# A change to a kernel

A Trainium2 kernel in Tile. Each change is traced through the code before it is run; then its result is given, and at the end why.

## The inputs

From the reference program:

~~~python
D_MODEL = 1024
BATCH = 1
SEQ = 512
DEPTH = 2
CTX_LEN = 256
GRID_W = 64
N_MOD = 6
RMS_EPS = 1e-6
NEG_INF = -1e30
D_POOL = D_MODEL // 2
POOL_WINDOWS = (2, 4, 8, 16)
D_POOL_GROUP = D_POOL // len(POOL_WINDOWS)
NA_HEAD_DIM = 64
D_NA = D_MODEL - D_POOL
NA_HEADS = D_NA // NA_HEAD_DIM
WIN_R = 8
WIN_C = 16
D_IN_EVEN = D_POOL + 3 * D_NA
RW_HEAD = 64
RW_HEADS = D_MODEL // RW_HEAD
DECAY_LORA = 64
AAA_LORA = 64
GATE_LORA = 128
GN_EPS = 64e-5
D_FF = 4 * D_MODEL
DEPTH_2 = 1
MLA_HEADS = 8
MLA_NOPE = 64
MLA_ROPE = 32
MLA_V = 64
MLA_Q_LORA = 512
MLA_KV_LORA = 256
DIL_HEADS = 8
DIL_HEAD_DIM = 64
DIL_PATTERNS = ((128, 1), (512, 4), (2048, 16))
DIL_WIDTH = DIL_HEADS * DIL_HEAD_DIM
MIX_WIDTH = MLA_HEADS * MLA_V + DIL_WIDTH
IN_COLS = MLA_Q_LORA + MLA_KV_LORA + MLA_ROPE + 3 * DIL_WIDTH
D_FF_2 = 2816
CONV_WIDTH = 3
ROPE_THETA = 10000.0
EPS = 1e-6
Q_BLOCK = 128
NEG_INF_2 = -1e30
_drawn_inputs = setup_inputs
def setup_inputs(seed=0):
    out = dict(first_inputs(seed))
    for name, value in second_inputs(seed + 1).items():
        if name != "x":
            out[name + "_2"] = value
    return out
def setup_inputs(seed=0):
    import zlib
    import numpy as np
    out = dict(_drawn_inputs(seed))
    spreads = {}
    factors = {'ev_rpb': 8.0,
     'rw_w1': 8.0,
     'rw_w2': 8.0,
     'rw_a0': 4.463,
     'rw_a1': 5.624,
     'rw_a2': 5.61,
     'rw_kk': 3.672,
     'rw_lnb': 8.0,
     'b_ada_2': 3.474,
     'g_mix_norm_2': 8.0,
     'g_q_lat_2': 8.0,
     'g_kv_lat_2': 8.0,
     'g_mla_q_nope_2': 8.0,
     'g_mla_q_pe_2': 8.0,
     'g_mla_k_nope_2': 8.0,
     'g_mla_k_pe_2': 8.0,
     'g_dil_q_2': 8.0,
     'g_dil_k_2': 8.0,
     'g_ffn_norm_2': 4.488,
     'b_conv_2': 8.0}
    for name, (base, spread) in spreads.items():
        noise = np.random.default_rng([zlib.crc32(name.encode()), seed]).standard_normal(out[name].shape)
        drawn = base * np.exp(spread * noise) if base else spread * noise
        out[name] = jnp.asarray(drawn.astype(out[name].dtype))
    for name, factor in factors.items():
        out[name] = (out[name] * factor).astype(out[name].dtype)
    return out
~~~

## The kernel

This version passes the check below. Parts that the changes do not touch are left out, as marked.

~~~python
import itertools
import math
from contextlib import ExitStack
import numpy as np
import concourse.bass as bass
import concourse.tile as tile
from concourse import mybir
F32 = mybir.dt.float32
F32R = mybir.dt.float32r
BF16 = mybir.dt.bfloat16
I32 = mybir.dt.int32
AF = mybir.ActivationFunctionType
ALU = mybir.AluOpType
AX = mybir.AxisListType
PSUM = bass.MemoryType.PSUM
DRAM = bass.MemoryType.DRAM
NX, NC_, D = 512, 256, 1024
NT = NX + NC_
NEG = -1e30
WSTART = (0, 8, 24, 32)
CH = 64
# ... lines 22 to 46 left out
NCOLS = _cols_layout()
CST = {}
def _consts():
    parts = {}
# ... lines 51 to 60 left out
        tt = np.arange(64)
# ... lines 62 to 71 left out
    strict = (s[:, None] < s[None, :]).astype(float)
    incl = (s[:, None] <= s[None, :]).astype(float)
    blk = np.concatenate([strict, incl], 1)
# ... lines 75 to 82 left out
    cols = []
# ... lines 84 to 103 left out
def prep(inp):
# ... lines 105 to 108 left out
    cols = np.zeros((128, NCOLS), np.float32)
    def put(name, arr):
        o, n = COLS[name]
        assert arr.shape == (128, n), (name, arr.shape)
        cols[:, o:o + n] = arr
# ... lines 114 to 132 left out
    one = np.ones(64, np.float32)
# ... lines 134 to 173 left out
    a["pos"] = np.ascontiguousarray(g["positions_2"].reshape(4, 128).T)
    return a
class Split:
    def __init__(self, pool, groups, tag="h", kb=8):
        self.t = {}
        for g, v, n, o in groups:
            self.t[g] = [pool.tile([128, kb, n], F32R, name=f"{tag}_{g}{p}", tag=f"{tag}_{g}{p}") for p in ("hi", "lo")]
    def tok(self, part, g):
# ... lines 182 to 187 stand in the diff
        nc = self.nc
        self.pools, self.side = [], {}
# ... lines 190 to 213 stand in the diff
        self.side[q] = side
        return q
    def const(self, name):
        o, n = CST[name]
        t = self.cp.tile([128, n], F32, name="c_" + name)
        self.nc.sync.dma_start(t, self.p.i["cst"][:, o:o + n])
        return t
    def late(self):
        nc = self.nc
# ... lines 223 to 452 stand in the diff
        self.stages = stages
        self.side = None
    def tap(self, name, ap):
        if self.dbg is not None and name in self.dbg:
            self.nc.sync.dma_start(self.dbg[name], ap)
    def col(self, name, j=0, n=1):
        o, k = COLS[name]
        return self.cols[:, o + j:o + j + n]
    def cst(self, name):
        o, n = CST[name]
        return self.cstt[:, o:o + n]
    def pt(self, tag, shape=(128, 512)):
        return self.psp[tag].tile(list(shape), F32, name=tag, tag=tag)
    def wload(self, src, n, queue=None):
# ... lines 467 to 469 left out
    def wsplit(self, src, n=2048, eng=None):
# ... lines 471 to 477 left out
    def mm3(self, out, lhs, rhs, first=True, last=True):
        mm = self.nc.tensor.matmul
        mm(out, lhs[0], rhs[0], start=first, stop=False)
        mm(out, lhs[0], rhs[1], start=False, stop=False)
        return mm(out, lhs[1], rhs[0], start=False, stop=last)
# ... lines 483 to 485 left out
    def rsqrt_small(self, v, n, g="", sqrt=True):
        nc = self.nc
        i = self.small.tile([128, n], I32, name="rs_r", tag=f"rs_r{g}")
        t = self.small.tile([128, n], F32, name="rs_t", tag=f"rs_t{g}")
        r = i.bitcast(F32)
        if sqrt:
            nc.scalar.activation(t, v, AF.Sqrt)
            nc.vector.reciprocal(r, t)
        else:
            nc.vector.tensor_scalar(i, v.bitcast(I32), -0.5, float(0x5F3759DF), ALU.mult, ALU.add)
        for _ in range(1 if sqrt else 3):
            nc.vector.scalar_tensor_tensor(t, r, -0.5, r, ALU.mult, ALU.mult)
            nc.vector.tensor_tensor(t, t, v, ALU.mult)
            nc.vector.scalar_tensor_tensor(r, t, 1.5, r, ALU.add, ALU.mult)
        return r
    def bcast(self, r, n, bc=None, ng=1, rb=None):
        nc = self.nc
        nt = n // 128
        rb = rb or self.tmp.tile([128, 4, 128], F32, name="rb", tag="t")
        nc.vector.tensor_copy(rb[:, :nt, :].rearrange("p t (g k) -> p t g k", g=ng),
                              r.rearrange("p (t g) -> p t g", g=ng).unsqueeze(3).to_broadcast([128, nt, ng, 128 // ng]))
        bc = self.pt("st") if bc is None else bc
        for tt in range(nt):
            nc.tensor.matmul(bc[:, tt * 128:(tt + 1) * 128], rb[:, tt, :], self.cst("ident"), start=True, stop=True)
        return bc
# ... lines 511 to 519 left out
        ps = self.pt(f"s{g}")
# ... lines 521 to 524 left out
                nc.tensor.matmul(ps[:, :256], self.cst("one").to_broadcast([128, 128]), sq, start=i == 0, stop=i == len(blocks) - 1)
# ... lines 526 to 539 left out
        for tt in range(2):
            nc.tensor.transpose(ps[:, 256 + tt * 128:384 + tt * 128], acc[:, tt * 128:(tt + 1) * 128], self.cst("ident"))
# ... lines 542 to 545 left out
        return self.bcast(r, 256, ps, rb=self.gt(g).rearrange("p (t k) -> p t k", t=2))
    def modulate(self, blocks, g, bc, acol, scol, hi, lo, f32=None):
# ... lines 548 to 559 left out
    def residual(self, xs, ys, g, bc, gcol, pool=False):
# ... lines 561 to 568 left out
        last = None
# ... lines 570 to 605 left out
        ps = self.pt(self.adatag)
        for v in range(nv):
            for m in range(2):
                nc.tensor.transpose(ps[:, (m * nv + v) * 128:(m * nv + v + 1) * 128], acc[v][:, m * 128:(m + 1) * 128], self.cst("ident"))
# ... lines 610 to 639 left out
        sums = {}
# ... lines 641 to 663 left out
            self.small = E(tc.tile_pool(name="small", bufs=3))
# ... lines 665 to 669 left out
            self.cols = c.tile([128, NCOLS], F32, name="cols")
            nc.sync.dma_start(self.cols, self.i["cols"])
            n = sum(CST["inve"])
            self.cstt = c.tile([128, n], F32, name="cst")
# ... lines 674 to 685 left out
        self.xp = self.tc.alloc_tile_pool(name=self.uniq("xp"), bufs=1, side="right")
# ... lines 687 to 693 left out
    def psum_swap(self, old, **bufs):
        for t in reversed(old):
            self.psp.pop(t).release()
        for t, b in bufs.items():
            self.psp[t] = self.tc.alloc_tile_pool(name="ps_" + t, bufs=b, space=PSUM)
# ... lines 699 to 709 left out
        _, v, n, o = g
# ... lines 711 to 792 left out
        def finish(g):
            gi, v = fine.index(g), g[1]
            if g[0] not in h:
                h[g[0]] = Split(act, [q for q in groups if q[0] == g[0]])
            hs = h[g[0]]
            self.modulate(self.stream(g), gi, bcs.pop(g), lambda i: A2[:, i, v:v + 1],
                          lambda i: self.mod[layer][:, 24 + i, v:v + 1], hs.tok(0, g), hs.tok(1, g))
# ... lines 800 to 868 left out
    def even_mixer(self, act, ap, kv, h):
        tc, nc = self.tc, self.nc
        vd = self.dram.tile([NX, 512], F32, name="v_rows")
# ... lines 872 to 895 left out
        self.side = self.ada_vec("ada0", "adab0", self.vecs01(), range(8, 20), self.mod[0])
        with ExitStack() as ctx:
            E = ctx.enter_context
            p1 = E(tc.tile_pool(name="ev1", bufs=2))
            p2 = E(tc.tile_pool(name="ev2", bufs=2))
# ... lines 901 to 964 left out
    def pool_group(self, p2, gi, ps, n, o, poolw, po):
        nc = self.nc
        W = n + 16
# ... lines 968 to 971 left out
        cur, s0, s1, h = up, 0, W, 0
# ... lines 973 to 984 left out
        ps = self.pt("st")
        nc.tensor.matmul(ps[:, :n], poolw[:, gi * 128:(gi + 1) * 128], t[:, :n], start=True, stop=True)
        nc.scalar.activation(po[:, gi, o:o + n], ps[:, :n], AF.Copy, scale=self.col("psc", gi))
    def attend(self, p2, qt, b, qP, kT, vd, vctx, chi, clo):
        nc = self.nc
        O = self.pt("st")
# ... lines 991 to 995 left out
        for hb in range(4):
# ... lines 997 to 1024 left out
            bi = self.pv(p2, O[:, hb * 128:(hb + 1) * 128], es, [[v[:, h * 64:(h + 1) * 64] for v in vs] for h in (hb * 2, hb * 2 + 1)])
# ... lines 1026 to 1030 left out
        if b is None:
            o = NX + qt * 128
            dst = lambda t: t[:, :, o:o + 128]
            src = O.rearrange("p (k t) -> p k t", k=4)
        else:
            dst = lambda t: t[:, :, :NX].rearrange("p k (r b c) -> p k r b c", r=8, b=4)[:, :, :, b, :]
            src = O.rearrange("p (k r c) -> p k r c", k=4, r=8)
        self.split_sb(dst(chi), dst(clo), src)
    def pv(self, pool, out, es, vs):
# ... lines 1040 to 1042 left out
        for e in es:
            pt = self.pt("b")
            for i in range(n):
                nc.tensor.transpose(pt[:, i * 128:(i + 1) * 128], e[:, i * 128:(i + 1) * 128], self.cst("ident"))
            pT = pool.tile([128, 512], F32, name="pT", tag="pT", bufs=3)
            nc.any.tensor_copy(pT[:, :n * 128], pt[:, :n * 128])
            pTs.append(pT)
        for i in range(n):
            for hh in range(2):
                bi = nc.tensor.matmul(out[hh * 64:(hh + 1) * 64], vs[hh][i], pTs[hh][:, i * 128:(i + 1) * 128], start=i == 0, stop=i == n - 1)
        return bi
    def layer1(self, bcs):
        tc, nc = self.tc, self.nc
        dt = lambda n, shape: self.dram.tile(shape, F32, name=n)
        self.kd, self.kkd = dt("kd", [8, 128, NT]), dt("kkd", [8, 128, NT])
        self.rd, self.vd = dt("rd", [8, 128, NX]), dt("vd", [D, NX])
        self.vt = dt("vt", [2, NT, D])
        self.zd, self.gd = dt("zd", [D, NX]), dt("gd", [D, NX])
        self.sd, self.td = dt("sd", [8, 2, 128, NT]), dt("td", [8, 2, 128, NT])
# ... lines 1062 to 1093 stand in the diff
        self.xp = tc.alloc_tile_pool(name="xp", bufs=1)
        self.x = self.xp.tile([128, 8, NX], F32, name="x")
        nc.sync.dma_start(self.x, xd)
        y = self.y = self.xp.tile([128, 8, NX], F32, name="y")
        gr = (("x", 0, NX, 0),)
        for g, _, n, o in self.halves(gr):
            for m in range(8):
                ps = self.pt("mm")
                for k in range(early, 8):
                    nc.tensor.matmul(ps[:, :n], wcol(m, k), z[:, k, o:o + n], start=k == early, stop=k == 7)
                nc.vector.tensor_tensor(y[:, m, o:o + n], ps[:, :n], yp[:, m, o:o + n], ALU.add)
        wop.release()
        scan.release("right")
        self.wpools(self.wctx)
        with ExitStack() as ctx:
            E = ctx.enter_context
# ... lines 1110 to 1118 left out
    def features(self, A1, bcs, xd):
# ... lines 1120 to 1122 left out
        mp, p2, hp, xxp = pool("l1m", 1), pool("l1f", 2), pool("l1h", 1), pool("l1x", 1)
# ... lines 1124 to 1134 left out
        parts = (("c", 0, NC_), ("x", 0, 255), ("x", 255, 257))
        for gi, (g, (_, o, n)) in enumerate(zip(self.halves(self.groups()), parts)):
# ... lines 1137 to 1149 left out
        self.tmp = pool("tmp", 3)
        self.psum(mm=4, st=3, a=1)
# ... lines 1152 to 1162 left out
        both, xo = self.groups(), (("x", 0, NX, 0),)
# ... lines 1164 to 1205 left out
        pss = [(self.pt("mm"), self.pt("mm")) for _ in both_lora]
        for part in parts:
# ... lines 1208 to 1210 left out
        for (_, _, func), ps in zip(both_lora, pss):
# ... lines 1212 to 1216 left out
        ps = self.pt("mm")
# ... lines 1218 to 1223 left out
        first = lambda j, wname, groups: (self.wsplit(self.i[wname][0]), mix(j, groups))
# ... lines 1225 to 1240 left out
        def evac_k(b, pss):
# ... lines 1242 to 1247 left out
                sq = self.tmp.tile([128, 512], F32, name="sq", tag="t")
# ... lines 1249 to 1255 left out
            for o, n in ((0, NC_), (NC_, NX)):
                bc = self.bcast(r[:, o // 64:(o + n) // 64], n, ng=2)
# ... lines 1258 to 1269 left out
        def values(first):
            w, act = first
            later = lambda: None
            for u in range(4):
                if u:
                    w = self.wsplit(self.i["wv"][u])
                cs = slice(u * 256, (u + 1) * 256)
                pairs = ((NX, 0), (0, NC_), (256, NC_ + 256))
                pss = [self.pt("mm") for _ in pairs]
# ... lines 1279 to 1285 left out
                for ps, (o, r0) in zip(pss, pairs):
# ... lines 1287 to 1290 left out
                    vt = p2.tile([128, NT], F32, name="vt", tag="kblk")[:, :512]
# ... lines 1292 to 1294 left out
                    if o < NX:
                        raw.append(p2.tile([128, NT], F32, name="vraw", tag="rev")[:, :512])
                        nc.scalar.copy(raw[-1], ps)
                later()
                def later(u=u, cs=cs, raw=raw, vts=vts):
                    for r0, vt in vts:
# ... lines 1301 to 1304 left out
                        for k in range(2):
                            r1 = (NC_ if r0 < NC_ else NT + NC_) - (r0 + k * 128 + 128)
                            nc.sync.dma_start(self.vt[1, r1:r1 + 128, cs], t[:, k * 256:(k + 1) * 256])
                    for m in range(2):
                        ps = self.pt("v")
                        for tt in range(4):
                            nc.tensor.transpose(ps[:, tt * 128:(tt + 1) * 128], raw[tt // 2][:, tt % 2 * 256 + m * 128:tt % 2 * 256 + (m + 1) * 128],
                                                self.cst("ident"))
                        t = p2.tile([128, NT], F32, name="vblk", tag="kkblk")[:, :NX]
                        nc.scalar.copy(t, ps)
                        nc.sync.dma_start(self.vd[u * 256 + m * 128:u * 256 + (m + 1) * 128, :], t)
            later()
        wv = first(3, "wv", both)
        for q in (self.tmp, lp, self.wrp, xxp, hp):
            q.release()
# ... lines 1320 to 1326 stand in the diff
        return scan
    def dense(self, ps, n, w, stride, off, act, o=0):
        hi, lo = act
        k1 = hi.shape[1]
        for k in range(k1):
            s = slice(k * stride + off, k * stride + off + 128)
            self.mm3(ps[:, :n], (w[0][:, s], w[1][:, s]), (hi[:, k, o:o + n], lo[:, k, o:o + n]), k == 0, k == k1 - 1)
    def rope_tables(self, p, t1):
# ... lines 1335 to 1339 left out
        nc.sync.dma_start(gn, self.i["grope"].to_broadcast([128, 192]))
# ... lines 1341 to 1348 left out
        rest = 2 * math.pi
# ... lines 1350 to 1361 left out
        for name, o, c0, half in (("qd", 0, 0, 32), ("kd", 64, 0, 32), ("q", 128, 32, 16), ("k", 160, 32, 16)):
# ... lines 1363 to 1374 left out
    def head_sums(self, t2, x, v):
        nc = self.nc
        _, h, c = x.shape
        sq = t2.tile([128, 512], F32, name="sq", tag="sq")[:, :h * c].rearrange("p (h c) -> p h c", h=h)
        nc.scalar.activation(sq, x, AF.Square)
        nc.vector.tensor_reduce(v, sq, AX.X, ALU.add)
    def rope(self, t2, x, tabs, dst):
        nc = self.nc
        sh = list(x.shape)
        half = sh[-1] // 2
# ... lines 1385 to 1393 left out
    def stage2(self, bcs):
# ... lines 1395 to 1397 left out
        with ExitStack() as ctx:
# ... lines 1399 to 1403 left out
            p1 = ctx1.enter_context(tc.tile_pool(name="s2a1", bufs=1))
            qlh, qll = p1.tile([128, 4, NX], F32R, name="qlh"), p1.tile([128, 4, NX], F32R, name="qll")
            kvh, kvl = p1.tile([128, 2, NX], F32R, name="kvh"), p1.tile([128, 2, NX], F32R, name="kvl")
            kt = p1.tile([128, 4, 32], F32, name="kt")
            sc = p1.tile([128, 1], F32, name="scg")
            nc.vector.tensor_scalar(sc, self.col("gq"), 96.0 ** -0.5, None, ALU.mult)
            t2 = ctx1.enter_context(tc.tile_pool(name="s2t", bufs=2))
# ... lines 1411 to 1449 left out
                        nc.tensor.transpose(ps[:, tt * 32:(tt + 1) * 32], kp[:, tt * 128:(tt + 1) * 128], self.cst("ident")[0:32, 0:32])
# ... lines 1451 to 1507 left out
                        nc.tensor.transpose(ps[0:96, tt * 128:(tt + 1) * 128], ys[tt][:, h], self.cst("ident"))
# ... lines 1509 to 1596 left out
        self.psum(mm=6, s0=1, s1=1)
# ... lines 1598 to 1646 left out
        qs = slice(i * 128, (i + 1) * 128)
# ... lines 1648 to 1675 left out
    ins = {k: nc.dram_tensor(f"in_{k}_dram", v.shape, mybir.dt.from_np(v.dtype), kind="ExternalInput").ap() for k, v in arrays.items()}
# ... lines 1677 to 1682 left out
~~~

## The check

Each version is built for the chip and then run in the instruction-level simulator with its race detector on. The run must end, and the outputs must be finite and agree with the reference within bounds. A version can fail by a data race, a semaphore race, a deadlock, NaN or inf, wrong values, a read of memory that it has not written, or a refusal by the build. The simulator fills memory that was never written with NaN and refuses most reads of bytes that still belong to an earlier tile. Tile gives a tile its slot at its first write; tiles of one tag take their slots in the order in which the code first writes them, while other ready work may be reordered; a deadlock over slots is found when the kernel is built.

## Change 1, to the kernel above

~~~diff
--- before.py
+++ after.py
@@ -182,6 +182,7 @@
         return self.t[g[0]][part][:, :, g[3] % NX:g[3] % NX + g[2]]
     def __call__(self, k, g):
         return [self.t[g[0]][p][:, k, g[3] % NX:g[3] % NX + g[2]] for p in (0, 1)]
+PINNED = ("EngineType.PE", "EngineType.DVE", "EngineType.Activation", "EngineType.Pool")
 class Scan:
     def __init__(self, prog):
         self.p, self.nc = prog, prog.nc
@@ -190,24 +191,28 @@
         self.cp = self.pool("sc_c", 1, "right")
         self.sp = self.pool("sc_s", 1, "right")
         self.hp = {0: self.pool("sc_h0", 1, "right")}
-        self.fp = self.pool("sc_f", 1, "right")
+        self.fp = {0: self.pool("sc_f", 1, "right")}
         self.mscan, self.bdiag = self.const("mscan"), self.const("bdiag")
         self.mreset = self.cp.tile([128, NT], BF16, name="mreset")
         nc.vector.memset(self.mreset, 1.0)
         nc.vector.memset(self.mreset[:, ::CH], 0.0)
-        self.P, self.Ld = {}, {}
+        self.P = []
+        for d in range(2):
+            P = self.cp.tile([128, NT // CH, 1 + CH], F32, name=f"P{d}")
+            nc.vector.memset(P[:, :, 0:1], 1.0)
+            self.P.append(P)
+        self.Ld = {}
         self.fixed(0)
         self.al = self.cp.tile([128, 8], F32, name="al")
         self.be = self.cp.tile([128, 8], F32, name="be")
         ka = prog.col("ka", 0, 8)
         nc.vector.tensor_scalar(self.al, ka, 0.5, None, ALU.mult)
         nc.vector.tensor_scalar(self.be, ka, -0.5, 1.0, ALU.mult, ALU.add)
+        self.B = {}
+        self.open = {"E": 0, "G": 0}
     def fixed(self, i):
-        nc = self.nc
-        P = self.P[i] = self.cp.tile([128, 2, NT // CH, 1 + CH], F32, name=f"P{i}")
-        nc.vector.memset(P[:, :, :, 0:1], 1.0)
         Ld = self.Ld[i] = self.cp.tile([128, 32, 32], F32, name=f"Ld{i}")
-        nc.gpsimd.memset(Ld[:, 24:, :], 0.0)
+        self.nc.gpsimd.memset(Ld[:, 24:, :], 0.0)
     def pool(self, name, bufs, side="left"):
         q = self.p.tc.alloc_tile_pool(name=name, bufs=bufs, side=side)
         self.pools.append(q)
@@ -223,230 +228,328 @@
         self.p.psum_swap(("mm", "v"), u=2, z=1, y=1)
         self.cp = self.pool("sc_c1", 1)
         self.tmp, self.zp = self.pool("tmp", 3), self.pool("sc_z", 3)
-        self.vp, self.xp = self.pool("sc_v", 2), self.pool("sc_x", 1)
+        self.vp, self.xp = self.pool("sc_v", 1), self.pool("sc_x", 1)
         self.hp[1] = self.pool("sc_h1", 1)
+        self.hp[2] = self.pool("sc_h2", 1)
+        self.fp[1] = self.pool("sc_f1", 1)
         self.fixed(1)
         self.T = self.cp.tile([128, 24, 64], F32, name="T")
         for q in (0, 2):
             nc.gpsimd.memset(self.T[q * 32:q * 32 + 32, :, 32:64], 0.0)
-    def interleave(self, work, steps, first=0):
-        for k, i in enumerate(work):
-            g = steps[first + k * (len(steps) - first) // len(work)]
-            self.p.tc.add_manual_dep(i, g.name, mybir.DependencyInfo(mybir.DependencyClass.NoSync, mybir.DependencyReason.DATA), reason="interleave")
+        cur = nc.cur_bb
+        self.mark = len(cur.bb.instructions)
+    def pin(self):
+        traced = self.nc.cur_bb.bb.instructions
+        last = {}
+        for i in traced[self.mark:]:
+            if str(i.engine) not in PINNED:
+                continue
+            if i.engine in last:
+                self.p.tc.add_manual_dep(i, last[i.engine], mybir.DependencyInfo(mybir.DependencyClass.NoSync, mybir.DependencyReason.DATA),
+                                         reason="order")
+            last[i.engine] = i.name
     def drop(self, q):
         q.release()
         self.pools.remove(q)
     def release(self, side):
         for q in [q for q in reversed(self.pools) if self.side[q] == side]:
             self.drop(q)
-    def front(self, blk):
+    order = staticmethod(lambda d, t: ((slice(0, NT), t),) if d == 0 else
+                         ((slice(0, NC_), t[:, NC_ - 1::-1]), (slice(NC_, NT), t[:, :NC_ - 1:-1])))
+    def elements(self, blk):
         nc = self.nc
         C0 = math.exp(-0.5)
         NP, NPC = NT // CH, NC_ // CH
+        dr1 = slice(64, 128)
+        v3 = lambda t: t.rearrange("p (c t) -> p c t", t=CH)
+        fp, P = self.fp[0], self.P
+        b = self.B[blk] = {}
+        def load(name, n, src, own=True):
+            q = self.fp[blk % 2] if own else fp
+            t = q.tile([128, n], F32, name=name, tag=name)
+            nc.sync.dma_start(t, src)
+            return t
+        def loads():
+            b["k"], b["kk"] = load("kin", NT, self.p.kd[blk]), load("kkin", NT, self.p.kkd[blk])
+            b["sg", 0], b["ta", 0] = load("sg", NT, self.p.sd[blk, 0], False), load("ta", NT, self.p.td[blk, 0], False)
+            b["r"] = load("rin", NX, self.p.rd[blk])
+            b["brk"] = fp.tile([128, 128], F32, name="brk", tag="brk")
+            nc.gpsimd.tensor_scalar(b["brk"], self.bdiag, self.p.col("rk", blk), None, ALU.mult)
+            b["bon"] = self.p.pt("a")
+            b["PC"] = self.hp[blk % 3].tile([128, 2, NP], F32, name="PC", tag="PC")
+        def decay(d):
+            def go():
+                if d:
+                    b["sg", 1], b["ta", 1] = load("sg", NT, self.p.sd[blk, 1], False), load("ta", NT, self.p.td[blk, 1], False)
+                s, ta = b["sg", d], b["ta", d]
+                cs = b["cs", d] = self.fp[min(blk, d)].tile([128, NT], F32, name="cs", tag="cs")
+                nc.vector.tensor_tensor_scan(cs, self.mreset, s, 0.0, ALU.mult, ALU.add)
+                nc.scalar.activation(P[d][:, :, 1:], v3(cs), AF.Exp, scale=-C0)
+                nc.scalar.activation(cs, cs, AF.Exp, scale=C0)
+                bk = b["bk", d] = fp.tile([128, NP, 3, CH], F32, name="bk", tag=f"bk{d}")
+                nc.scalar.activation(bk[:, :, 1, :], v3(ta), AF.Identity, scale=self.al[:, blk:blk + 1], bias=self.be[:, blk:blk + 1])
+                for o, t in self.order(d, b["kk"]):
+                    nc.vector.scalar_tensor_tensor(ta[:, o], ta[:, o], 1.0, t, ALU.add, ALU.mult)
+                nc.vector.tensor_copy(b["PC"][:, d], P[d][:, :, CH])
+            return go
+        def keys(d):
+            def go():
+                bk, cs = b["bk", d], b["cs", d]
+                f = bk[:, :, 1, :]
+                for o, t in self.order(d, b["k"]):
+                    c = slice(o.start // CH, o.stop // CH)
+                    nc.gpsimd.tensor_tensor(f[:, c], f[:, c], v3(t), ALU.mult)
+                nc.vector.tensor_tensor(bk[:, :, 0, :], v3(b["ta", d]), v3(cs), ALU.mult)
+                nc.scalar.copy(bk[dr1, :, 2, :], bk[dr1, :, 0, :])
+                pr = b["pr", d] = self.fp[min(blk, 1)].tile([128, NX], F32, name="prod", tag="prod" if blk else "sg")
+                r = b["r"]
+                nc.gpsimd.tensor_tensor(v3(pr), v3(r if d == 0 else r[:, ::-1]), f[:, NPC:], ALU.mult)
+            return go
+        def bonus(d):
+            def go():
+                bk, cs, pr = b["bk", d], b["cs", d], b["pr", d]
+                nc.vector.tensor_tensor(bk[:, :, 1, :], bk[:, :, 1, :], v3(cs), ALU.mult)
+                nc.tensor.matmul(b["bon"], b["brk"], pr if d == 0 else pr[:, ::-1], start=d == 0, stop=d == 1)
+                if d:
+                    vb = b["vb"] = (self.fp[1] if blk else self.hp[0]).tile([128, NX], F32, name="vb", tag="vb", bufs=3 if blk else 1)
+                    nc.scalar.copy(vb, b["bon"])
+            return go
+        return [loads] + [f(d) for d in range(2) for f in (decay, keys, bonus)]
+    def grams(self, blk):
+        nc = self.nc
+        NP, NPC = NT // CH, NC_ // CH
         ident = self.p.cst("ident")
-        fp, hp, P, Ld = self.fp, self.hp[blk % 2], self.P[blk % 2], self.Ld[blk % 2]
         dr = (slice(0, 64), slice(64, 128))
         v3 = lambda t: t.rearrange("p (c t) -> p c t", t=CH)
-        def load(name, n, src, bufs=None):
-            t = fp.tile([128, n], F32, name=name, tag=name, bufs=bufs)
-            nc.sync.dma_start(t, src)
-            return t
-        k, kk, r = load("kin", NT, self.p.kd[blk]), load("kkin", NT, self.p.kkd[blk]), load("rin", NX, self.p.rd[blk])
-        order = (lambda t: ((slice(0, NT), t),),
-                 lambda t: ((slice(0, NC_), t[:, NC_ - 1::-1]), (slice(NC_, NT), t[:, :NC_ - 1:-1])))
-        brk = hp.tile([128, 128], F32, name="brk")
-        nc.gpsimd.tensor_scalar(brk, self.bdiag, self.p.col("rk", blk), None, ALU.mult)
-        bon = self.p.pt("a")
-        TW, A = [], []
-        for d in range(2):
-            s, ta = load("sg", NT, self.p.sd[blk, d]), load("ta", NT, self.p.td[blk, d])
-            cs = fp.tile([128, NT], F32, name="cs", tag="cs")
-            nc.vector.tensor_tensor_scan(cs, self.mreset, s, 0.0, ALU.mult, ALU.add)
-            nc.scalar.activation(P[:, d, :, 1:], v3(cs), AF.Exp, scale=-C0)
-            nc.scalar.activation(cs, cs, AF.Exp, scale=C0)
-            bk = fp.tile([128, NP, 3, CH], F32, name="bk", tag="bk", bufs=2)
-            f = bk[:, :, 1, :]
-            nc.scalar.activation(f, v3(ta), AF.Identity, scale=self.al[:, blk:blk + 1], bias=self.be[:, blk:blk + 1])
-            for o, t in order[d](kk):
-                nc.vector.scalar_tensor_tensor(ta[:, o], ta[:, o], 1.0, t, ALU.add, ALU.mult)
-            for o, t in order[d](k):
-                c = slice(o.start // CH, o.stop // CH)
-                nc.vector.tensor_tensor(f[:, c], f[:, c], v3(t), ALU.mult)
-            pr = fp.tile([128, NX], F32, name="prod", tag="sg")
-            nc.vector.tensor_tensor(v3(pr), v3(r if d == 0 else r[:, ::-1]), f[:, NPC:], ALU.mult)
-            nc.tensor.matmul(bon, brk, pr if d == 0 else pr[:, ::-1], start=d == 0, stop=d == 1)
-            nc.vector.tensor_tensor(bk[:, :, 0, :], v3(ta), v3(cs), ALU.mult)
-            nc.vector.tensor_tensor(f, f, v3(cs), ALU.mult)
-            nc.scalar.copy(bk[dr[1], :, 2, :], bk[dr[1], :, 0, :])
-            ac, al = hp.tile([128, NPC, 1, CH], F32, name=f"ac{d}"), hp.tile([128, NP - NPC, 2, CH], F32, name=f"al{d}")
-            ks = (kk[:, :NC_], kk[:, NC_:]) if d == 0 else (kk[:, NC_ - 1::-1], kk[:, :NC_ - 1:-1])
-            for t, x, ps in ((ac, ks[0], slice(0, NPC)), (al, ks[1], slice(NPC, NP))):
-                nc.vector.scalar_tensor_tensor(t[:, :, 0, :], v3(x), -0.5, P[:, d, ps, :CH], ALU.mult, ALU.mult)
-            nc.vector.tensor_tensor(al[:, :, 1, :], v3(r if d == 0 else r[:, ::-1]), P[:, d, NPC:, 1:], ALU.mult)
-            tw = [hp.tile([128, 8 if i else 4, 2, 3 if i else 2, CH], F32, name=f"tw{d}{i}") for i in range(2)]
-            side = lambda h, c: bk[dr[h], c, h:h + 2, :].rearrange("p a t -> p (a t)")
-            for g in range(3):
-                na, t = (2, tw[1][:, g * 4 - 4:g * 4]) if g else (1, tw[0])
-                pss = [self.p.pt("a")[:, :4 * na * CH].rearrange("p (c a t) -> p c a t", c=4, a=na) for h in range(2)]
+        b, Ld = self.B[blk], self.Ld[blk % 2]
+        na = (1, 2, 2)
+        def piece(d, g):
+            def go():
+                hp = self.hp[blk % 3 if g == 2 else blk % 2]
+                kk, r, P = b["kk"], b["r"], self.P[d]
+                al = b["al", d, g] = hp.tile([128, 4, na[g], CH], F32, name="al", tag=f"al{d}{g}")
+                if d == 0:
+                    kt = kk[:, g * 256:g * 256 + 256]
+                    rt = r[:, g * 256 - 256:g * 256]
+                else:
+                    kt = kk[:, NC_ - 1::-1] if g == 0 else kk[:, ::-1][:, g * 256 - 256:g * 256]
+                    rt = r[:, ::-1][:, g * 256 - 256:g * 256]
+                ps = slice(g * 4, g * 4 + 4)
+                nc.vector.scalar_tensor_tensor(al[:, :, 0, :], v3(kt), -0.5, P[:, ps, :CH], ALU.mult, ALU.mult)
+                if g:
+                    nc.vector.tensor_tensor(al[:, :, 1, :], v3(rt), P[:, ps, 1:], ALU.mult)
+                tw = b["tw", d, g] = hp.tile([128, 4, 2, 1 + na[g], CH], F32, name="tw", tag=f"tw{d}{g}")
+                bk = b["bk", d]
+                side = lambda h, c: bk[dr[h], c, h:h + 2, :].rearrange("p a t -> p (a t)")
+                pss = [self.p.pt("a")[:, :4 * na[g] * CH].rearrange("p (c a t) -> p c a t", c=4, a=na[g]) for h in range(2)]
                 for c in range(4):
                     for h in range(2):
-                        rhs = al[dr[h], (g - 1) * 4 + c] if g else ac[dr[h], c]
-                        nc.tensor.matmul(pss[h][:, c], side(h, g * 4 + c), rhs.rearrange("p a t -> p (a t)"), start=True, stop=True)
+                        nc.tensor.matmul(pss[h][:, c], side(h, g * 4 + c), al[dr[h], c].rearrange("p a t -> p (a t)"), start=True, stop=True)
                 for h in range(2):
-                    mask = self.mscan.rearrange("p (a t) -> p a t", a=2)[:, :na].unsqueeze(1).to_broadcast([128, 4, na, CH])
-                    nc.vector.tensor_tensor(t[:, :, h, :na, :], pss[h], mask, ALU.mult)
-                if g == 1:
-                    continue
-                n, c0 = (8, 4) if g else (4, 0)
-                pts = [self.p.pt("a") for h in range(2)]
-                for c in range(n):
+                    mask = self.mscan.rearrange("p (a t) -> p a t", a=2)[:, :na[g]].unsqueeze(1).to_broadcast([128, 4, na[g], CH])
+                    nc.vector.tensor_tensor(tw[:, :, h, :na[g], :], pss[h], mask, ALU.mult)
+                pts = [self.p.pt("a")[:, :256].rearrange("p (c k) -> p c k", c=4) for h in range(2)]
+                for c in range(4):
                     for h in range(2):
-                        nc.tensor.transpose(pts[h][:, c * 64:(c + 1) * 64], side(h, c0 + c), ident[dr[h], dr[h]])
+                        nc.tensor.transpose(pts[h][:, c], side(h, g * 4 + c), ident[dr[h], dr[h]])
                 for h in range(2):
-                    nc.scalar.copy(tw[g > 0][:, :, h, na, :], pts[h][:, :n * 64].rearrange("p (c k) -> p c k", k=64))
+                    nc.scalar.copy(tw[:, :, h, na[g], :], pts[h])
                 for q in range(4):
                     rows = slice(q * 32, q * 32 + 32)
-                    nc.scalar.copy(Ld[rows, d * NP + c0:d * NP + c0 + n], tw[g > 0][rows, :, q // 2, 0, q % 2 * 32:q % 2 * 32 + 32])
-            TW.append(tw)
-            A.append((ac, al))
-        vb = hp.tile([128, NX], F32, name="vb")
-        nc.scalar.copy(vb, bon)
-        self.now = blk, TW, A, vb
-    def rest(self, z=None):
+                    nc.scalar.copy(Ld[rows, d * NP + g * 4:d * NP + g * 4 + 4], tw[rows, :, q // 2, 0, q % 2 * 32:q % 2 * 32 + 32])
+            return go
+        return [piece(d, g) for g in range(3) for d in range(2)]
+    def solve(self, blk):
+        nc, sp = self.nc, self.sp
+        Ld = self.Ld[blk % 2]
+        b = self.B[blk]
+        def steps(eng, r):
+            M, tmp = b["M"], b["Mt"]
+            for s in r:
+                a = M[:, s + 1:, s:s + 1].to_broadcast([128, 31 - s, s])
+                c = M[:, s:s + 1, :s].to_broadcast([128, 31 - s, s])
+                t = tmp[:, :(31 - s) * s].rearrange("p (a b) -> p a b", b=s)
+                eng.tensor_tensor(t, a, c, ALU.mult)
+                eng.tensor_tensor(M[:, s + 1:, :s], M[:, s + 1:, :s], t, ALU.add)
+        def start():
+            M = b["M"] = sp.tile([128, 32, 32], F32, name="M")
+            b["Mt"] = sp.tile([128, 32 * 32], F32, name="Mt", tag="Mt")
+            nc.vector.transpose(M, Ld.rearrange("p u t -> p t u"))
+        def last():
+            steps(nc.vector, range(21, 31))
+            nc.vector.memset(b["M"].rearrange("p a b -> p (a b)")[:, 0:1024:33], 1.0)
+        def back():
+            M = b["M"]
+            Dd = b["Dd"] = sp.tile([128, 32, 32], F32, name="Dd", tag="Mt")
+            nc.vector.transpose(Dd.rearrange("p u s -> p s u"), M.rearrange("p t s -> p s t"))
+            nc.vector.transpose(Ld.rearrange("p u t -> p t u"), M)
+        return [start, lambda: steps(nc.vector, range(1, 11)), lambda: steps(nc.gpsimd, range(11, 21)), last, back]
+    def fold(self, blk):
         nc = self.nc
         NP, NPC = NT // CH, NC_ // CH
-        blk, TW, A, vb = self.now
-        P, Ld = self.P[blk % 2], self.Ld[blk % 2]
-        rows = slice(blk * 128, (blk + 1) * 128)
         dr = (slice(0, 64), slice(64, 128))
-        T = self.T
-        tw = lambda d, p: TW[d][1][:, p - NPC] if p >= NPC else TW[d][0][:, p]
-        V = self.vp.tile([128, 2, NP, 64], F32, name="V")
-        for d in range(2):
-            for h in range(2):
-                cols = slice(blk * 128 + h * 64, blk * 128 + h * 64 + 64)
-                nc.sync.dma_start(V[dr[1 - h], d], self.p.vt[d, :, cols].rearrange("(c t) k -> t c k", t=CH))
-        sp = self.sp
-        M = sp.tile([128, 32, 32], F32, name="M")
-        tmp = sp.tile([128, 32 * 32], F32, name="Mt", tag="Mt")
-        nc.vector.transpose(M, Ld.rearrange("p u t -> p t u"))
-        for s in range(1, 31):
-            a = M[:, s + 1:, s:s + 1].to_broadcast([128, 31 - s, s])
-            b = M[:, s:s + 1, :s].to_broadcast([128, 31 - s, s])
-            t = tmp[:, :(31 - s) * s].rearrange("p (a b) -> p a b", b=s)
-            nc.gpsimd.tensor_tensor(t, a, b, ALU.mult)
-            nc.gpsimd.tensor_tensor(M[:, s + 1:, :s], M[:, s + 1:, :s], t, ALU.add)
-        nc.gpsimd.memset(M.rearrange("p a b -> p (a b)")[:, 0:1024:33], 1.0)
-        Tt = Ld
-        Dd = sp.tile([128, 32, 32], F32, name="Dd", tag="Mt")
-        nc.vector.transpose(Tt.rearrange("p u t -> p t u"), M)
-        nc.vector.transpose(Dd.rearrange("p u s -> p s u"), M.rearrange("p t s -> p s t"))
-        for q in range(4):
-            r = slice(q * 32, q * 32 + 32)
-            c0 = (q % 2) * 32
-            nc.scalar.copy(T[r, :, c0:c0 + 32], Dd[r, :24, :])
-        F = sp.tile([128, 24, 32], F32, name="F")
-        for d in range(2):
-            us = slice(d * NP, (d + 1) * NP)
-            fps = self.p.pt("f")
-            for p in range(NP):
+        T, Tt = self.T, self.Ld[blk % 2]
+        b = self.B[blk]
+        tw = lambda d, p: b["tw", d, p // 4][:, p % 4]
+        bank = {}
+        def diag(qs):
+            def go():
+                for q in qs:
+                    r = slice(q * 32, q * 32 + 32)
+                    c0 = (q % 2) * 32
+                    nc.scalar.copy(T[r, :, c0:c0 + 32], b["Dd"][r, :24, :])
+            return go
+        def low(d, i):
+            def go():
+                us = slice(d * NP, (d + 1) * NP)
+                if (d, i) == (0, 0):
+                    b["F"] = self.sp.tile([128, 24, 32], F32, name="F")
+                ps, F = self.p.pt("fa"[d]), b["F"]
+                for p in range(NP):
+                    for h in range(2):
+                        u, a, c = d * NP + p, h * 64, h * 64 + 32
+                        lhs, rhs = (tw(d, p)[a:a + 32, h, 0, 32:64], b["Dd"][a:a + 32, u, :]) if i == 0 else (Tt[c:c + 32, u, :], F[c:c + 32, u, :])
+                        nc.tensor.matmul(ps[c:c + 32, p * 32:(p + 1) * 32], lhs, rhs, start=True, stop=True)
                 for h in range(2):
-                    a, b = h * 64, h * 64 + 32
-                    nc.tensor.matmul(fps[b:b + 32, p * 32:(p + 1) * 32], tw(d, p)[a:a + 32, h, 0, 32:64], Dd[a:a + 32, d * NP + p, :],
-                                     start=True, stop=True)
-            for h in range(2):
-                b = h * 64 + 32
-                nc.scalar.copy(F[b:b + 32, us], fps[b:b + 32, :NP * 32].rearrange("p (c k) -> p c k", k=32))
-            tps = self.p.pt("f")
-            for p in range(NP):
-                for h in range(2):
-                    b = h * 64 + 32
-                    nc.tensor.matmul(tps[b:b + 32, p * 32:(p + 1) * 32], Tt[b:b + 32, d * NP + p, :], F[b:b + 32, d * NP + p, :], start=True, stop=True)
-            for h in range(2):
-                b = h * 64 + 32
-                nc.scalar.copy(T[b:b + 32, us, 0:32], tps[b:b + 32, :NP * 32].rearrange("p (c k) -> p c k", k=32))
-        FX = [self.xp.tile([128, 4, 2, 2 if g else 1, CH], F32, name=f"FX{g}") for g in range(3)]
-        for g in range(3):
-            n = 2 if g else 1
-            for c0 in range(0, 4, 4 // n):
-                pp = self.p.pt("f").rearrange("p (c d k) -> p c d k", c=4 // n, d=2)
+                    c = h * 64 + 32
+                    nc.scalar.copy(F[c:c + 32, us] if i == 0 else T[c:c + 32, us, 0:32], ps[c:c + 32, :NP * 32].rearrange("p (c k) -> p c k", k=32))
+            return go
+        def into(g, c0):
+            def go():
+                n = 2 if g else 1
+                if c0 == 0:
+                    b["FX", g] = self.xp.tile([128, 4, 2, n, CH], F32, name="FX", tag=f"FX{g}")
+                FX = b["FX", g]
+                pp = self.p.pt("fa"[c0 // 2]).rearrange("p (c d k) -> p c d k", c=4 // n, d=2)
                 for c in range(4 // n):
                     for d in range(2):
                         for h in range(2):
                             nc.tensor.matmul(pp[dr[h], c, d], T[dr[h], d * NP + g * 4 + c0 + c, :],
                                              tw(d, g * 4 + c0 + c)[dr[h], h, 1:].rearrange("p a k -> p (a k)"), start=True, stop=True)
-                nc.scalar.copy(FX[g][:, c0:c0 + 4 // n].rearrange("p c d a k -> p c d (a k)"), pp)
-        Y = self.p.pt("y")
+                nc.scalar.copy(FX[:, c0:c0 + 4 // n].rearrange("p c d a k -> p c d (a k)"), pp)
+            return go
+        return [diag((0, 1)), diag((2, 3)), low(0, 0), low(1, 0), low(0, 1), low(1, 1),
+                into(0, 0), into(1, 0), into(1, 2), into(2, 0), into(2, 2)]
+    def values(self, blk, g):
+        V = self.B[blk]["V", g] = self.vp.tile([128, 2, 4, 64], F32, name="V", tag=f"V{g}")
+        for d in range(2):
+            for h in range(2):
+                cols = slice(blk * 128 + h * 64, blk * 128 + h * 64 + 64)
+                self.nc.sync.dma_start(V[slice(64 - h * 64, 128 - h * 64), d], self.p.vt[d, g * 256:g * 256 + 256, cols].rearrange("(c t) k -> t c k", t=CH))
+    def chain(self, blk):
+        nc = self.nc
+        NP, NPC = NT // CH, NC_ // CH
+        dr = (slice(0, 64), slice(64, 128))
+        b = self.B[blk]
+        PC = b["PC"]
+        tw = lambda d, p: b["tw", d, p // 4][:, p % 4]
         each = [(h, d) for h in range(2) for d in range(2)]
-        yc = lambda p, d: slice((p - 4) * 64, (p - 3) * 64) if d == 0 else slice((NP - 1 - p) * 64, (NP - p) * 64)
-        val = lambda h, d, p: V[dr[1 - h], d, p]
-        for p in range(NPC, NP):
-            for h, d in each:
-                nc.tensor.matmul(Y[dr[h], yc(p, d)], val(h, d, p), tw(d, p)[dr[1 - h], h, 1, ::1 - 2 * d], start=p == NPC and d == 0, stop=False)
+        yc = lambda p, d: slice((p - NPC) * 64, (p - NPC + 1) * 64) if d == 0 else slice((NP - 1 - p) * 64, (NP - p) * 64)
+        val = lambda h, d, p: b["V", p // 4][dr[1 - h], d, p % 4]
+        Y = b["Y"] = self.p.pt("y")
         def begin(p):
             U = self.p.pt("u")
             for h, d in each:
-                bi = nc.tensor.matmul(U[dr[h], d * 64:d * 64 + 64], tw(d, p)[dr[1 - h], h, 0], val(h, d, p), start=d == 0, stop=p == 0 and d == 1)
-            return U, bi
+                nc.tensor.matmul(U[dr[h], d * 64:d * 64 + 64], tw(d, p)[dr[1 - h], h, 0], val(h, d, p), start=d == 0, stop=p == 0 and d == 1)
+            return U
         def zbegin(p):
             zq = self.p.pt("z")[:, :128].rearrange("p (d k) -> p d k", d=2)
             for h, d in each:
                 nc.tensor.matmul(zq[dr[h], d], tw(d, p)[dr[1 - h], h, 2 if p >= NPC else 1], val(h, d, p), start=d == 0, stop=False)
             return zq
-        steps = self.steps = []
-        Z, zq, (U, bi) = None, zbegin(0), begin(0)
+        Z, zq, U = None, zbegin(0), begin(0)
         for p in range(NP):
             g, c = p // 4, p % 4
-            at = [A[d][1][:, p - NPC] if g else A[d][0][:, p] for d in range(2)]
+            at = [b["al", d, g][:, c] for d in range(2)]
             if 0 < p < NP - 1:
                 zq = zbegin(p)
             if Z is not None:
                 for h, d in each:
-                    bi = nc.tensor.matmul(U[dr[h], d * 64:d * 64 + 64], at[d][dr[h], 0], Z[dr[h], d], start=False, stop=d == 1)
-            steps.append(bi.ins)
+                    nc.tensor.matmul(U[dr[h], d * 64:d * 64 + 64], at[d][dr[h], 0], Z[dr[h], d], start=False, stop=d == 1)
             X = self.zp.tile([128, 2, 64], F32, name="X")
             nc.scalar.copy(X, U[:, :128].rearrange("p (d k) -> p d k", d=2))
+            if Z is not None and p + 1 < NP:
+                nc.tensor.matmul(zq, self.p.cst("ident"), Z, start=False, stop=False)
+            if p + 1 < NP:
+                U = begin(p + 1)
+            yield
             Zn = None
             if p + 1 < NP:
-                if Z is not None:
-                    nc.tensor.matmul(zq, self.p.cst("ident"), Z, start=False, stop=False)
-                U, bn = begin(p + 1)
+                FX = b["FX", g]
                 for h, d in each:
-                    bi = nc.tensor.matmul(zq[dr[h], d], FX[g][dr[h], c, d, 1 if g else 0], X[dr[h], d], start=False, stop=d == 1)
-                steps.append(bi.ins)
+                    nc.tensor.matmul(zq[dr[h], d], FX[dr[h], c, d, 1 if g else 0], X[dr[h], d], start=False, stop=d == 1)
                 Zn = self.zp.tile([128, 2, 64], F32, name="Z")
-                nc.vector.tensor_tensor(Zn, zq, P[:, :, p, CH:].to_broadcast([128, 2, 64]), ALU.mult)
-            if g:
+                nc.vector.tensor_tensor(Zn, zq, PC[:, :, p].unsqueeze(2).to_broadcast([128, 2, 64]), ALU.mult)
+            if p < NPC:
+                for q in range(NPC + 2 * p, NPC + 2 * p + 2):
+                    for h, d in each:
+                        nc.tensor.matmul(Y[dr[h], yc(q, d)], val(h, d, q), tw(d, q)[dr[1 - h], h, 1, ::1 - 2 * d], start=q == NPC and d == 0, stop=False)
+            else:
+                FX = b["FX", g]
                 for h, d in each:
                     tk = slice(None, None, 1 - 2 * d)
                     nc.tensor.matmul(Y[dr[h], yc(p, d)], Z[dr[h], d], at[d][dr[h], 1, tk], start=False, stop=False)
-                    nc.tensor.matmul(Y[dr[h], yc(p, d)], X[dr[h], d], FX[g][dr[h], c, d, 0, tk], start=False, stop=p == NP - 1 and d == 1)
+                    nc.tensor.matmul(Y[dr[h], yc(p, d)], X[dr[h], d], FX[dr[h], c, d, 0, tk], start=False, stop=p == NP - 1 and d == 1)
             Z = Zn
-        y = self.tmp.tile([128, NX], F32, name="ysb", tag="t")
-        nc.scalar.copy(y, Y)
+            yield
+    def finish(self, blk):
+        b = self.B[blk]
+        y = b["y"] = self.tmp.tile([128, NX], F32, name="ysb", tag="ysb", bufs=1)
+        self.nc.scalar.copy(y, b["Y"])
         if blk == 0:
             self.p.tap("ysum0", y)
-        sq = self.tmp.tile([128, 512], F32, name="sq", tag="t")
-        nc.scalar.activation(sq, y, AF.Square)
-        Y = self.p.pt("f")
-        for tt in range(4):
-            nc.tensor.matmul(Y[:, tt * 2:tt * 2 + 2], sq[:, tt * 128:(tt + 1) * 128], self.p.cst("sel64"), start=True, stop=True)
-        v = self.p.small.tile([128, 8], F32, name="gnv", tag="gnv")
-        nc.vector.tensor_scalar(v, Y[:, :8], 64e-5, None, ALU.add)
-        r = self.p.rsqrt_small(v, 8, sqrt=False)
-        g = self.tmp.tile([128, NX], F32, name="rb", tag="t")
-        bc = self.p.bcast(r, NX, Y, ng=2, rb=g.rearrange("p (t k) -> p t k", k=128))
-        vd = sq
-        nc.sync.dma_start(vd, self.p.vd[rows, :])
-        nc.gpsimd.tensor_tensor(vd, vd, vb, ALU.mult)
-        nc.sync.dma_start(g, self.p.gd[rows, :])
-        nc.vector.scalar_tensor_tensor(y, y, self.p.col("lng", blk), bc, ALU.mult, ALU.mult)
-        nc.vector.scalar_tensor_tensor(y, y, self.p.col("lnb", blk), vd, ALU.add, ALU.add)
-        if z is not None:
-            nc.vector.tensor_tensor(z, y, g, ALU.mult)
-            return
-        nc.vector.tensor_tensor(y, y, g, ALU.mult)
-        nc.sync.dma_start(self.p.zd[rows, :], y)
+    def readout(self, blk, z=None):
+        nc = self.nc
+        b = self.B[blk]
+        rows = slice(blk * 128, (blk + 1) * 128)
+        def stats():
+            y = b["y"]
+            sq = b["sq"] = self.tmp.tile([128, 512], F32, name="sq", tag="sq", bufs=1)
+            nc.scalar.activation(sq, y, AF.Square)
+            ps = b["ps"] = self.p.pt("f")
+            for tt in range(4):
+                nc.tensor.matmul(ps[:, tt * 2:tt * 2 + 2], sq[:, tt * 128:(tt + 1) * 128], self.p.cst("sel64"), start=True, stop=True)
+            v = b["v"] = self.p.small.tile([128, 8], F32, name="gnv", tag="gnv")
+            nc.vector.tensor_scalar(v, ps[:, :8], 64e-5, None, ALU.add)
+            nc.sync.dma_start(sq, self.p.vd[rows, :])
+            nc.gpsimd.tensor_tensor(sq, sq, b["vb"], ALU.mult)
+        def spread():
+            r = self.p.rsqrt_small(b["v"], 8, sqrt=False)
+            g = b["g"] = self.tmp.tile([128, NX], F32, name="rb", tag="g", bufs=1)
+            b["bc"] = self.p.bcast(r, NX, b["ps"], ng=2, rb=g.rearrange("p (t k) -> p t k", k=128))
+            nc.sync.dma_start(g, self.p.gd[rows, :])
+        def apply():
+            y = b["y"]
+            nc.vector.scalar_tensor_tensor(y, y, self.p.col("lng", blk), b["bc"], ALU.mult, ALU.mult)
+            nc.vector.scalar_tensor_tensor(y, y, self.p.col("lnb", blk), b["sq"], ALU.add, ALU.add)
+            nc.vector.tensor_tensor(y if z is None else z, y, b["g"], ALU.mult)
+            if z is None:
+                nc.sync.dma_start(self.p.zd[rows, :], y)
+        return [stats, spread, apply]
+    def slot(self, blk, work=()):
+        at = {}
+        def put(pieces, places):
+            for f, k in zip(pieces, places, strict=True):
+                at.setdefault(k, []).append(f)
+        put(self.fold(blk)[9:], (0, 1))
+        if blk + 1 < 8:
+            put(self.solve(blk + 1), (0, 1, 2, 9, 10))
+            put(self.fold(blk + 1)[:9], (11, 12, 13, 14, 15, 16, 19, 20, 23))
+            put([lambda: self.values(blk + 1, 0), lambda: self.values(blk + 1, 1)], (8, 16))
+        if blk:
+            put([lambda: self.values(blk, 2)], (0,))
+        if blk > 0:
+            put(self.readout(blk - 1), (3, 5, 6))
+        if blk + 2 < 8:
+            put(self.elements(blk + 2), (0, 2, 4, 8, 7, 10, 12))
+            put(self.grams(blk + 2), (13, 14, 17, 18, 21, 22))
+        for k, f in work:
+            at.setdefault(k, []).append(f)
+        for k, _ in enumerate(self.chain(blk)):
+            for f in at.pop(k, ()):
+                f()
+        assert not at
+        self.finish(blk)
 class Prog:
     def __init__(self, tc, ins, out, dbg=None, stages=(0, 1, 2)):
         self.tc, self.nc, self.i, self.out, self.dbg = tc, tc.nc, ins, out, dbg
@@ -1062,32 +1165,40 @@
         xd = dt("xd", [128, 8, NX])
         scan = self.features(self.make_cols(1, self.col("ng", 32, 8), 1, 0, True), bcs, xd)
         scan.late()
-        scan.rest()
-        for blk in range(1, 7):
-            scan.front(blk)
-            scan.rest()
-        scan.front(7)
-        scan.drop(scan.fp)
+        fold = scan.fold(0)
+        for g in range(3):
+            scan.values(0, g)
+        for f in scan.elements(1) + fold[:9] + scan.grams(1):
+            f()
+        for blk in range(7):
+            scan.slot(blk)
+        scan.drop(scan.fp[0])
         scan.drop(scan.hp[0])
         wop = tc.alloc_tile_pool(name="l1w", bufs=1, side="right")
         z, yp = wop.tile([128, 8, NX], F32, name="z"), wop.tile([128, 8, NX], F32, name="yp")
         w = [wop.tile([128, 2048], F32, name=f"wo{u}") for u in range(4)]
         for u in range(4):
             nc.sync.dma_start(w[u], self.i["wo"][u])
-        scan.rest(z[:, 7, :])
         early = 6
-        for k in range(7):
+        for k in range(early):
             nc.sync.dma_start(z[:, k, :], self.zd[k * 128:(k + 1) * 128, :])
         wcol = lambda m, k: w[m // 2][:, k * 256 + m % 2 * 128:k * 256 + m % 2 * 128 + 128]
-        work = []
-        for m in range(8):
-            for n in range(2):
-                ps, o = self.pt("a"), slice(n * 256, n * 256 + 256)
-                for k in range(early):
-                    bi = nc.tensor.matmul(ps[:, :256], wcol(m, k), z[:, k, o], start=k == 0, stop=k == early - 1)
-                    work.append(bi.ins)
-                nc.scalar.copy(yp[:, m, o], ps[:, :256])
-        scan.interleave(work, scan.steps)
+        def part(i, half):
+            def go():
+                m, o = i // 2, slice(i % 2 * 256, i % 2 * 256 + 256)
+                ps = parts[i] if half else self.pt("a")
+                parts[i] = ps
+                for k in range(half * 3, half * 3 + 3):
+                    nc.tensor.matmul(ps[:, :256], wcol(m, k), z[:, k, o], start=k == 0, stop=k == early - 1)
+                if half:
+                    nc.scalar.copy(yp[:, m, o], ps[:, :256])
+            return go
+        parts = {}
+        scan.slot(7, [(2 + (2 * i + half) * 22 // 32, part(i, half)) for i in range(16) for half in range(2)])
+        nc.sync.dma_start(z[:, 6, :], self.zd[6 * 128:7 * 128, :])
+        for f in scan.readout(7, z[:, 7, :]):
+            f()
+        scan.pin()
         scan.release("left")
         self.psum(mm=4, s0=1, s1=1, s2=1, b=1)
         self.adatag = "b"
@@ -1320,7 +1431,8 @@
         self.wrp = pool("wrp", 1)
         self.psum(a=3, f=1, mm=3, v=1)
         scan = Scan(self)
-        scan.front(0)
+        for f in scan.elements(0) + scan.grams(0) + scan.solve(0):
+            f()
         values(wv)
         for q in (self.wrp, p2, mp, self.wsp):
             q.release()
~~~

### Trace

1. Hunks in order.
- H1: `PINNED` names PE, DVE, Activation, Pool.
- H2: `fp` becomes a dict; `P[d]` is [128,12,65], shared by all blocks; `fixed` keeps only `Ld`.
- H3: `late` sets `sc_v` to bufs 1, adds `sc_h2`, `sc_f1`, `mark`; `pin` chains each pinned engine in trace order. `front`/`rest` split into `elements`, `grams`, `solve`, `fold`, `values`, `chain`, `finish`, `readout`, and `slot` interleaves them. New tag list, some names kept from before: `PC`, `bk0/1`, `al{d}{g}`, `tw{d}{g}`, `V{g}`, `FX{g}`, `vb`, `prod`, `ysb`, `sq`, `g`. PSUM: a=3, f=1, u=2, z=1, y=1.
- H4: `layer1` runs slots 0..7, `part` pieces, then `pin`.
- H5: `features` runs `elements(0) + grams(0) + solve(0)`.

2. Positions. `chain` yields twice per p, so k=0..23; k=2p and 2p+1. The `put` lengths are 2, 5, 9, 2, 1, 3, 7, 6, all matching. `fold(0)` is first called at prologue and touches `self.T`, set in `late`. `rt` for g=0,d=0 is `r[:, -256:0]`, a slice that is empty or negative and never used; whether the builder accepts it is not printed.

3. Order in `elements(blk+2)`: list is loads, decay0, keys0, bonus0, decay1, keys1, bonus1 at 0, 2, 4, 8, 7, 10, 12. So decay1 (k=7) comes before bonus0 (k=8). Does decay1 need a slot that bonus0 still reads?
- `cs`: `self.fp[min(blk, d)]` gives fp[0] for d=0 and fp[1] for d=1. These are separate.
- `sg`, `ta` (fp[0], bufs 1): the last readers are decay0's scan and keys0 at k=4. Free by k=7.
- `prod` (fp[1]): pr0 is written at k=4 and read at k=8; pr1 is written at k=10.
- For blk=0 order is sequential; `pr` under `sg` is written after the scan of `s` and read by bonus0 before the next `sg` load.
No conflict arises here.

4. PSUM tag a (3 banks) with `bon`. `b["bon"]` is called at k=0 but first written at k=8 (`start=d == 0`), closed at k=12, copied to `vb`. Other writes of a between 8 and 12: fold pieces sit at 11 diag, 12 diag, 13 low(0,0) on f, 14 low(1,0) on a. `into(2,2)` at k=1 uses a and is copied at once. `grams` holds two `pss`, freed by the DVE mask, then two `pts`; at most three are needed, and frees depend on earlier-traced instructions. In the prologue, bon(1) closes before fold. In slot 7 each `part` pair opens and closes one tile in order. The bank count holds.

5. PSUM tag f (1 bank). `readout` stats at k=3 writes `ps`, spread at 5 reuses it as `bc`, apply at 6 reads it last. Other f tiles: `into(2,0)` at k=0, low(0,·) at 13 and 15, into at 19 and 20. None falls in 3..6. `Y`: finish(blk) copies it before chain(blk+1) writes it at p=0.

6. `hp` rotation. grams(blk+2) writes g=0 at k=13,14 and g=1 at 17,18 into hp[blk%2], the pool of block blk. Chain reads of g=0 `tw`/`al` end by p=3; Y seeding reads `tw(d,q)` for q=4..11 during p<4. For g=1 the last reads are p=7: the `at[d][..,1]` matmul precedes the yield k=15. Both are free. g=2 uses `blk % 3`: (blk+2)%3=(blk-1)%3, whose chain ended. Mixed pools: block 3 g=2 in hp[0], block 5 g=2 in hp[2], block 6 g=2 in hp[0] after block 3. `PC` rotates the same way and is written at k=2.

7. Dropping `hp[0]` before slot 7. Block 7 uses hp[1] for all g and PC (7%3=1, 7%2=1). Slot 7 runs readout(6), which reads `vb` of block 6 in fp[1], not dropped. `Ld[1]`, `T`, `sp` remain. Nothing in slot 7 reads hp[0] or fp[0].

8. `vb` with bufs 3 in fp[1]. vb(blk+2) is written in slot blk at k=12; vb(j) is read in slot j+1 at k=3. At that write, vb(blk-1) was read at k=3; live are blk, blk+1, blk+2. Three slots suffice.

9. `kin`, `kkin`, `rin` in fp[blk%2]. grams(blk+2) reads `kk`, `r` until k=22; block blk+3 loads into the other pool. `bk{d}` and `P[d]` of blk+2 are read until k=22 and rewritten at k=2 and 7 of the next slot. chain reads only `PC`. Column 0 of `P` is memset once and never overwritten.

10. `Ld`, `M`, `Mt`, `F`, `T`. In slot blk, solve(blk+1) uses Ld[(blk+1)%2], read at k=0, rewritten at k=10 as Tt, read at 15 and 16. grams(blk+2) writes Ld[blk%2], last read in the slot before. After `back`, columns 24: of `Ld` hold transposed `M` for padding systems: finite, strictly from zeros plus the diagonal in transposed form; only u<24 is consumed. `Dd` (tag Mt) is written at k=10 after `last` at 9, read until 14. `T` of block blk is read by into(2,·) at k=0,1 and rewritten at k=11 on. The data is read in traced order.

11. `FX{g}` bufs 1. FX0(blk+1) at k=19: FX0(blk) last read p=3. FX1(blk+1) at k=20,23: FX1(blk) last read p=7, k=15. FX2(blk) at k=0,1, first read p=8. `into(1,2)` uses "fa"[1]=a; shapes c=2,d=2,k=128 give 512.

12. `V{g}` bufs 1. values(blk+1,0) at k=8: V0 is read by `begin(3)` and `zbegin(3)`, both before k=6. values(blk+1,1) at k=16: `begin(7)` at p=6, `zbegin(7)` before k=14. values(blk,2) at k=0: first read q=8 at p=2. The SP queue is not pinned; the data and slot waits of these loads are on earlier instructions.

13. Slot 7 reading `zd`. `early = 6` loads z[0..5]; readout(5) ran in slot 6, before these loads. zd[6] is written in slot 7 at k=6 and loaded after. z[7] comes from readout(7). In stats the DMA into `sq` follows the matmul readers on a tracked tile.

14. GpSimd steps 11..20 between DVE steps are ordered by tile dependencies. `keys` on GpSimd uses SBUF operands only, with reversed views; `kk[:, ::-1][:, 0:256]` matches the former `kk[:, :NC_-1:-1]` start at 767.

15. `pin`. `add_manual_dep(i, last[...])` has the argument order of the removed `interleave`: the later instruction depends on the named one. Edges follow trace order, and steps 3 to 12 show the slot releases they look at traced before their reuse, so no cycle appears among them. Whether the traced list holds non-compute instructions is not printed.

16. SBUF. Growth is large. fp[1]: kin 3, kkin 3, rin 2, cs 3, prod 2, vb 6 = 19 KiB. hp[2]: 16.1 KiB. hp[0] and hp[1] each hold tw 2×(4+6+6)=32 and al 2×(1+2+2)=10. Savings: `P` 6 KiB, `V` 6 KiB. `tmp` goes from 6 to ysb, sq, g 6. In slot 7: left side about cp 10, tmp 6, zp 3, V 6, FX 10, hp1 42, hp2 16, fp1 19 = 112; right cp about 14, sp 11, l1w 64 = 89; sum 201 plus `cols`, `cst`, `small`, whose sizes are left out. The total cannot be formed; it is close to 208.

17. Forecast. No ordering, slot or value fault follows from the printed lines. The riskiest access is grams(blk+2) rewriting `tw{d}1` at k=17, closed by `hp = self.hp[blk % 3 if g == 2 else blk % 2]` and the places `(13, 14, 17, 18, 21, 22)`. The remaining risk is SBUF space in step 16. A pass is forecast.

Verdict before the run: it passes the check (chance of passing: 57 in 100).

### Result

The version passed the check. It also gave the right result on a Trainium2 chip.

## Why change 1 passed

A near version failed with a data race:

~~~text
PsumBankConflict: PSUM bank conflict (core 0): PE WRITE(a_12832) and the earlier PE WRITE(a_12832) both use PSUM bank 2, partitions 0-31, and nothing orders them: the earlier instruction is PE instruction #6528 and engine PE is only synchronized with PE instructions through #6522. PSUM collision: two Tensor Engine matmuls from different row tiles (stationary operands at SBUF partitions 0 and 64, tiling mode 64x128) write the same PSUM bank quadrant (partitions 0-127 and 0-127) without ordering. The PE array runs different row tiles of one tiling mode concurrently; on trn2 this is NRT error 1004 (PSUM_COLLISION) at 4 or more fp32 columns per matmul and silently wrong sums at 1-2 columns.
[cut]
~~~

From that version to this one (the hunks that bear on the fault; 5 others are left out):

~~~diff
--- before.py
+++ after.py
@@ -349,9 +349,10 @@
                     mask = self.mscan.rearrange("p (a t) -> p a t", a=2)[:, :na[g]].unsqueeze(1).to_broadcast([128, 4, na[g], CH])
                     nc.vector.tensor_tensor(tw[:, :, h, :na[g], :], pss[h], mask, ALU.mult)
-                pt = self.p.pt("a").rearrange("p (c h k) -> p c h k", c=4, h=2)
+                pts = [self.p.pt("a")[:, :256].rearrange("p (c k) -> p c k", c=4) for h in range(2)]
                 for c in range(4):
                     for h in range(2):
-                        nc.tensor.transpose(pt[:, c, h], side(h, g * 4 + c), ident[dr[h], dr[h]])
-                nc.scalar.copy(tw[:, :, :, na[g], :], pt)
+                        nc.tensor.transpose(pts[h][:, c], side(h, g * 4 + c), ident[dr[h], dr[h]])
+                for h in range(2):
+                    nc.scalar.copy(tw[:, :, h, na[g], :], pts[h])
                 for q in range(4):
                     rows = slice(q * 32, q * 32 + 32)
~~~

The tightest place is the transpose loop in `grams`. `side(h, c)` is `bk[dr[h], c, h:h + 2, :]`: 64 partitions starting at 0 or 64, so the two heads run on different row tiles. Each transpose writes all 128 partitions by 64 columns, and the inner `for h in range(2)` issues the two heads back to back.

The rule stands in the Trainium skill, "PSUM — Partial Sum Buffer", and the message agrees with it: TensorE writes from different row tiles of one tiling mode into one bank × quadrant collide unless software orders them, and the chip raises error 1004 from 4 fp32 columns up.

The line that keeps it right is `pts = [self.p.pt("a")[:, :256]... for h in range(2)]`. Each head gets its own one-bank tile, and both stay live until the copies after all eight transposes. Each bank sees a single row tile. `pss` is split by `h` in the same way, as in the removed `front`.

The near version packed both heads into one `pt = self.p.pt("a")`, 4 × 2 × 64 = 512 columns. Its message names one tile, `a_12832`, on both sides, operands at partitions 0 and 64, tiling 64x128, outputs 0-127. Among the printed writes of tag a, only these transposes put operands from partitions 0 and 64 into all 128 partitions of one tile, so #6528 and the write that met it are two of them, one from each head. That version on a chip: not run.

The trace in hindsight. The forecast was right, but the trace missed the risk the near version shows. Step 4 counted "two `pss`" and "two `pts`" only against the three banks of tag a; no step asked whether row tiles share a bank quadrant. Steps 3 to 13 decided the forecast, and their slot positions recount correctly.

Step 16 is false in "right cp about 14": `mscan` 512, `bdiag` 512, `mreset` 1536, `P` 6240, `Ld0` 4096, `al`/`be` 64 give 12960 bytes, 12.7 KiB, so the sum is near 200, not 201. The step also sums slot 7, which is not the fullest point: before the two drops the right side holds cp 12.7, sp 11, `hp[0]` 44 with its `vb`, and `fp[0]` 35.5 (kin 3, kkin 3, rin 2, sg 3, ta 3, cs 3, brk 0.5, bk 18), about 103 against 88, so slots 0 to 6 come to about 215 with the left 112.

Steps 2, 15 and 16 rested on left-out lines or builder behaviour. The pass settles them: the unused `rt` slice builds, `pin` forms no cycle, SBUF fits.

To carry over. When matmuls or transposes on 64-partition operands are regrouped or their PSUM tiles repacked, list each write's operand start partition and output quadrants. Writes of one tiling mode from partitions 0 and 64 that cover the same quadrants of one bank need separate banks (here separate PSUM tiles) or an ordering between them.
